# A change to a kernel

A Trainium2 kernel in raw Bass. Each change is traced through the code before it is run; then its result is given, and at the end why.

## The inputs

From the reference program:

~~~python
D_MODEL = 1024
BATCH = 1
SEQ = 512
DEPTH = 1
NSA_HEADS = 16
NSA_KV_GROUPS = 2
NSA_HEADS_PER_GROUP = NSA_HEADS // NSA_KV_GROUPS
NSA_HEAD_DIM = 64
CMP_BLOCK = 32
CMP_STRIDE = 16
CMP_HIDDEN = 256
SLC_BLOCK = 64
SLC_TOPN = 16
WINDOW = 512
Q_BLOCK = 128
ROPE_THETA = 500000.0
ROPE_DIM = NSA_HEAD_DIM // 4
FORCED_SCORE = 1.0e4
RET_HEADS = 8
RET_KEY_DIM = 64
RET_VAL_DIM = 128
RET_CHUNK = 128
RET_ROPE_THETA = 10000.0
D_FF = 2816
EPS = 1e-6
GN_EPS = 1e-5
NEG_INF = -1e30
NSA_Q_W = NSA_HEADS * NSA_HEAD_DIM
NSA_KV_W = NSA_KV_GROUPS * NSA_HEAD_DIM
NSA_GATE_W = 3 * NSA_HEADS
RET_QK_W = RET_HEADS * RET_KEY_DIM
RET_V_W = RET_HEADS * RET_VAL_DIM
IN_WIDTHS = (NSA_Q_W, NSA_KV_W, NSA_KV_W, NSA_KV_W, NSA_KV_W, NSA_KV_W, NSA_KV_W,
             NSA_GATE_W, RET_QK_W, RET_QK_W, RET_V_W, RET_V_W, 2 * D_MODEL)
D_IN = sum(IN_WIDTHS)
CHUNK = 64
D_MIX = D_MODEL
DIFF_HEADS = 4
DIFF_QK_DIM = 64
DIFF_V_DIM = 2 * DIFF_QK_DIM
DIFF_WIDTH = DIFF_HEADS * DIFF_V_DIM
def setup_inputs(seed=0):
    out = dict(first_inputs(seed))
    for name, value in second_inputs(seed + 1).items():
        if name != "x":
            out[name + "_2"] = value
    return out
def setup_inputs(seed=0):
    import zlib
    import numpy as np
    out = dict(_drawn_inputs(seed))
    spreads = {}
    factors = {'ffn1_norm': 5.458,
     'mix_norm': 4.074,
     'cmp_pos_emb': 3.727,
     'ret_gn_gain': 8.0,
     'ffn2_norm': 7.522,
     'final_norm': 2.933,
     'rel_bias_2': 3.162,
     'ada_b_2': 4.879,
     'norm_g_2': 3.673,
     'diff_q_norm_2': 8.0,
     'diff_k_norm_2': 8.0,
     'diff_lambda_2': 5.944,
     'diff_sub_norm_2': 4.576,
     'mla_q_a_norm_2': 8.0,
     'mla_kv_a_norm_2': 8.0,
     'w_uq_2': 3.551,
     'w_uk_2': 3.914,
     'mla_q_norm_2': 8.0,
     'mla_k_norm_2': 8.0}
    for name, (base, spread) in spreads.items():
        noise = np.random.default_rng([zlib.crc32(name.encode()), seed]).standard_normal(out[name].shape)
        drawn = base * np.exp(spread * noise) if base else spread * noise
        out[name] = __import__('jax').numpy.asarray(drawn.astype(out[name].dtype))
    for name, factor in factors.items():
        out[name] = (out[name] * factor).astype(out[name].dtype)
    return out
~~~

## The kernel

This version passes the check below. Parts that the changes do not touch are left out, as marked.

~~~python
from contextlib import ExitStack
import math
import numpy as np
import concourse.bass as bass
from concourse import mybir
F32 = mybir.dt.float32
F32R = mybir.dt.float32r
BF16 = mybir.dt.bfloat16
I32 = mybir.dt.int32
ALU = mybir.AluOpType
ACT = mybir.ActivationFunctionType
AX = mybir.AxisListType.X
P = 128
S = 512
# ... lines 15 to 23 left out
HEADS = 16
GROUPS = 2
DH = 64
NCMP = (S - 32) // 16 + 1
NCP = 32
NROW = 2 * NCP
# ... lines 30 to 42 left out
C_ID, C_ONE = 0, 128
C_COSN, C_SINN, C_COSR, C_SINR = (256 + 512 * i for i in range(4))
C_SWAP, C_CAUS, C_CM01, C_CADD = (2304 + 128 * i for i in range(4))
C_PERM = C_CADD + 128
# ... lines 47 to 49 left out
C_END = C_HALF + 256
# ... lines 51 to 54 left out
G_EPS2, G_ROOT, G_OUT = 120, 0, 8
N_VEC = 96
def constants():
# ... lines 58 to 64 left out
    for b in (0, 64):
        for i in range(8):
            c[b + i + 8, C_SWAP + b + i] = 1.0
            c[b + i, C_SWAP + b + i + 8] = 1.0
    t = np.arange(S, dtype=np.float32)
    for half, rot, theta, cc, cs in ((8, 16, 500000.0, C_COSN, C_SINN), (32, 64, 10000.0, C_COSR, C_SINR)):
# ... lines 71 to 78 left out
    c[:, C_CAUS:C_CAUS + P] = np.where(k[None, :] <= k[:, None], 0.0, NEG)
    for j in range(NT):
        q = j * P + np.arange(P)
        seen = np.zeros((P, NCP), np.float32)
        seen[:, :NCMP] = (16 * np.arange(NCMP)[None, :] + 31) <= q[:, None]
        c[:, C_CM01 + j * NCP:C_CM01 + (j + 1) * NCP] = seen
        c[:, C_CADD + j * NCP:C_CADD + (j + 1) * NCP] = np.where(seen > 0, 0.0, NEG)
# ... lines 86 to 97 left out
def build(nc, A, out):
    ctx = ExitStack()
    with ctx:
        ctx.enter_context(nc.allow_non_contiguous_dma(reason="short vectors of one number a feature"))
        names = {}
        def sem(name):
            if name not in names:
                names[name] = ctx.enter_context(nc.semaphore(name))
            return names[name]
        base = [16512]
        def at(name, shape, dt, offset=None):
            size = int(np.prod(shape[1:])) * 4
            if offset is None:
                offset = base[0]
                base[0] += (size + 31) // 32 * 32
            assert offset + size <= 229344, (name, offset + size)
            return nc.alloc_sbuf_tensor_at(name, shape, dt, offset=offset)
        cst = at("cst", [P, C_END], F32)
        col = at("col", [P, G_END], F32)
# ... lines 117 to 125 left out
        KB = 1024
# ... lines 127 to 145 left out
        rsf = at("rsf", [P, S], F32, ARENA + 78 * KB)
# ... lines 147 to 149 left out
        vrow = at("vrow", [N_VEC, P], F32, ARENA + 16 * KB)
        a_hi = at("a_hi", [P, KD, S], F32R, ARENA)
        a_lo = at("a_lo", [P, KD, S], F32R, ARENA + 16 * KB)
        N0 = ARENA + 32 * KB
        qT = at("qT", [P, KD, S], F32, N0)
        kv_c = at("kv_c", [P, 2, S], F32, N0 + 16 * KB)
        kv_s = at("kv_s", [P, 2, S], F32, N0 + 20 * KB)
        kz = at("kz", [P, 2, GROUPS, S], F32, N0 + 24 * KB)
        mask = at("mask", [P, S], F32, N0 + 32 * KB)
        vtok = at("vtok", [P, NT, 256], F32, N0 + 40 * KB)
        gates = at("gates", [P, NT, 48], F32, N0 + 44 * KB)
        T3 = at("T3", [P, 2, 16, NROW], F32, ARENA)
        w1 = at("w1", [P, 16, 256], F32, ARENA + 8 * KB + 256)
        w1v = [at(f"w1v{i}", [P, n, 256], F32, o) for i, (n, o) in enumerate(((8, ARENA + 84 * KB), (4, ARENA + 80 * KB), (4, N0 + 34 * KB)))]
        hid = at("hid", [P, 256], F32, ARENA + 25 * KB)
        posT = at("posT", [P, 2, 16], F32, ARENA + 25 * KB)
        pos_tok = at("pos_tok", [16, P], F32, ARENA + 26 * KB + 64)
        gl = [at(f"gl{i}", [P, 256], F32, ARENA + (27 + i) * KB) for i in range(2)]
        hidT = at("hidT", [P, 2, 2, GROUPS, NCP], F32, ARENA + 29 * KB)
# ... lines 169 to 175 stand in the diff
        sstat = at("sstat", [P, 3, HEADS], F32, N0 + 38 * KB)
        kct = [at(f"kct{i}", [P, GROUPS, NCP], F32, N0 + 38 * KB + 512 + 256 * i) for i in range(2)]
        Pm = [at(f"Pm{i}", [P, 2, S], F32, ARENA + (80 + 4 * i) * KB) for i in range(2)]
        PTm = [at(f"PTm{i}", [P, 2, S], F32, ARENA + (88 + 4 * i) * KB) for i in range(2)]
        rq = at("rq", [P, 4, S], F32, N0)
        rk = at("rk", [P, 4, S], F32, N0 + 8 * KB)
        rv = at("rv", [P, NT, 1024], F32, N0 + 16 * KB)
        dec = [at(f"dec{i}", [P, S], F32, N0 + (40 + 2 * i) * KB)[:, :] for i in range(2)] + [cst[:, C_COSN:C_COSN + S], cst[:, C_SINN:C_SINN + S]]
        rS = [at(f"rS{i}", [P, S], F32, N0 + (44, 46, 36, 38)[i] * KB) for i in range(4)]
        rsum = at("rsum", [P, NT, 4], F32, ARENA + 98 * KB)
        rstd = at("rstd", [P, S], F32, N0 + 38 * KB)
        rinv = at("rinv", [P, S], F32, N0 + 44 * KB)
        ro = at("ro", [P, RH, S], F32, ARENA + 80 * KB)
        r_hi = at("r_hi", [P, KD, S], F32R, N0)
        r_lo = at("r_lo", [P, KD, S], F32R, N0 + 16 * KB)
        rout = at("rout", [P, S], F32, N0 + 36 * KB)
        rsil = [at(f"rsil{i}", [P, S], F32, N0 + (32, 34, 40, 42)[i] * KB) for i in range(4)]
        m_hi = at("m_hi", [P, KD, S], F32R, ARENA + 64 * KB)
        m_lo = at("m_lo", [P, KD, S], F32R, ARENA + 80 * KB)
        sg = [cst[:, C_COSN:C_COSN + S], cst[:, C_SINN:C_SINN + S]]
        mixed, mt = cst[:, C_COSR:C_COSR + S], cst[:, C_SINR:C_SINR + S]
# ... lines 197 to 217 left out
        rs_rows = [at("rs_rows0", [P, S], F32R, 16512 + 4 * C_SWAP), at("rs_rows1", [P, S], F32R, ARENA + 90 * KB)]
        pick = at("pick", [P, 64], F32R, 16512 + 4 * C_PERM)
        pick_wide = at("pick_wide", [P, 2, 4, 64], F32R, ARENA + 68 * KB)
        cosM, sinM = cst[:, C_COSN:C_COSN + S], cst[:, C_SINN:C_SINN + S]
        posb, pen = cst[:, C_COSR:C_COSR + S], cst[:, C_SINR:C_SINR + S]
# ... lines 223 to 250 left out
        bank = [ctx.enter_context(nc.psum_tensor(f"bank{i}", [P, S], F32)) for i in range(4)]
        turned = ctx.enter_context(nc.psum_tensor("turned", [P, 2, S], F32))
        bank += [turned[:, i, :] for i in range(2)]
        bank += [ctx.enter_context(nc.psum_tensor(f"bank{i}", [P, S], F32)) for i in (6, 7)]
        ident = cst[:, C_ID:C_ID + P]
        ones = cst[:, C_ONE:C_ONE + P]
# ... lines 257 to 273 left out
        def ffn_slabs(f):
            wg, wu = rows(A[f + "_w_gate"][0]), rows(A[f + "_w_up"][0])
            wd = rows(A[f + "_w_down"][0])
            for half in range(2):
# ... lines 278 to 281 left out
                if f == "ffn1" and half == 0:
# ... lines 283 to 288 left out
        ffn_slabs("ffn1")
        wi = rows(A["w_in"][0])
# ... lines 291 to 296 left out
        wna, wnr = rows(A["w_branch_nsa"][0]), rows(A["w_branch_ret"][0])
# ... lines 298 to 304 left out
        stage("wout", [cols_slab(rows(A["w_out"][0]), (c, c + 256)) for c in range(0, D, 256)], 8)
        ffn_slabs("ffn2")
        wa, wz = rows(A["ada_w_2"][0]), rows(A["w_in_2"][0])
        stage("cq", [cols_slab(wz, (Z_CQ, Z_CKV)), cols_slab(wz, (Z_CKV, Z_KR), (Z_KR, Z_G), (Z_KR, Z_G))], 4)
        stage("dqa", [cols_slab(wz, (c, c + 256)) for c in range(Z_DQ, Z_DQ + 768, 256)], 6)
        wuq = A["w_uq_2"][0].rearrange("(k p) (h e) -> p k h e", p=P, h=4)
# ... lines 311 to 313 left out
        stage("ukv", [([(0, 1, 0, 512, rows(A["w_uk_2"][0])), (1, 2, 0, 512, rows(A["w_uv_2"][0]))], 2, 512)], 8)
        stage("dv", [cols_slab(wz, (c, c + 256)) for c in range(Z_DV, Z_CQ, 256)], 8)
        stage("zg", [cols_slab(wz, (Z_G + c, Z_G + c + 256)) for c in (512, 768, 0, 256)], 8)
        wo2 = rows(A["w_out_2"][0])
# ... lines 318 to 354 left out
        VECS = [(g, rows_of(v)) for g, v in (
            (G_F1, A["ffn1_norm"][0]), (G_MIX, A["mix_norm"][0]), (G_F2, A["ffn2_norm"][0]), (G_FIN, A["final_norm"]),
            (G_N2, A["norm_g_2"][0]), (G_C, A["c_2"][0]), (G_ADAB, A["ada_b_2"][0]), (G_QA, A["mla_q_a_norm_2"][0]),
            (G_KVA, A["mla_kv_a_norm_2"][0]), (G_SUB, A["diff_sub_norm_2"][0]),
            (G_QN, A["mla_q_norm_2"][0, 0:128]), (G_KN, A["mla_k_norm_2"][0, 0:128]))]
        VECS += [(G_GN, A["ret_gn_gain"][0]), (G_LAM + 4, rows_of(A["mla_q_a_norm_2"][0]))]
        HALF_VECS = [(G_DQ, row_of(A["diff_q_norm_2"][0])), (G_DK, row_of(A["diff_k_norm_2"][0])),
                     (G_QP, row_of(A["mla_q_norm_2"][0, 128:192])), (G_KP, row_of(A["mla_k_norm_2"][0, 128:192])),
                     (G_LAM, A["diff_lambda_2"][0])]
        N_VEC_DMAS = len(VECS) - 1 + 2 * len(HALF_VECS)
# ... lines 365 to 395 left out
        def _(sp):
            def load(dst, src, name):
                sp.dma_start(dst, src).then_inc(sem(name), 16)
            def load_x(half):
                q = slice(half * D // 2, (half + 1) * D // 2)
                for t in range(NT):
                    load(xin[:, t, q], A["x"][0, t * P:(t + 1) * P, q], f"xin_landed{half}")
# ... lines 403 to 421 left out
            load(cst[:, 0:2 * P], A["consts"][:, 0:2 * P], "ident_landed")
            load_x(0)
            load_x(1)
            for s, (parts, kt, w) in enumerate(slabs):
                for tile in late.get(s - 4, []):
                    swap_halves(*tile)
                if s == 2:
                    for g, v in VECS[1:]:
                        load(vrow[g:g + v.shape[0], :], v, "vec_landed")
                    for g, v in HALF_VECS:
                        for r0 in (0, 64):
                            load(vrow[g:g + v.shape[0], r0:r0 + 64], v, "vec_landed")
                    load(cst[:, 2 * P:], A["consts"][:, 2 * P:], "const_landed")
# ... lines 435 to 445 left out
                if 3 <= s < 19:
                    i = s - 3
                    if i >= 3:
                        sp.wait_ge(sem("ada_used"), i - 2)
                    load(ada_w[i % 3][:, :], wa[:, i // 2, 1536 * (i % 2):1536 * (i % 2) + 1536], f"ada_landed{i % 3}")
                if s == first_slab["qk"] + 1:
                    sp.wait_ge(acc_full, first_acc["qk"])
# ... lines 453 to 460 stand in the diff
                    for buf in w1v:
                        n = buf.shape[1]
                        load(buf[:, :, :], A["cmp_v_w1"][0].rearrange("(c p) n -> p c n", p=P)[:, c0:c0 + n, :], "cmp_landed")
                        c0 += n
                if s == first_slab["zg"] + 1:
                    for i in range(2):
                        sp.wait_ge(sem(f"bias_stored{i}"), 128)
                    for h in range(4):
                        for t in range(NT):
# ... lines 470 to 473 left out
                            load(bias[:, t, :], bias_dram[h, t * P:(t + 1) * P, :], f"bias_landed{t}")
                if s == first_slab["ffn1_up1"] + 3:
                    sp.wait_ge(sem("ada_used"), 16)
                    for i in range(2):
                        load(gate_b[32 * i:32 * i + 1, :], A["ada_b_2"][0:1, 2 * D + S * i:2 * D + S * i + S], "gate_b_landed")
                if s == first_slab["ffn1_down1"] + 4:
                    sp.wait_ge(sem("mod_rows_ready"), 3)
                    for j in range(6):
                        q = 32 * (j % 4)
                        load(mod_dram[j * S:(j + 1) * S].rearrange("(o n) -> o n", o=1), mod_rows[j // 4][q:q + 1, :], "mod_stored")
                if s == first_slab["ffn1_down1"] + 6:
                    sp.wait_ge(sem("mod_stored"), 16 * 6)
                    load(mod_turn[:, :], mod_dram[0:2 * D].rearrange("(k p) -> k p", p=P), "mod_landed")
                if s == first_slab["zg"] + 2:
                    sp.wait_ge(sem("nm_ready"), attended(U0 + 19))
                    load(gate_row[:, :], mod_dram[2 * D:3 * D].rearrange("(o n) -> o n", o=1).broadcast_to([P, D]), "gate_landed")
                for pair, at_slab in enumerate((first_slab["rv"], first_slab["rv"], first_slab["rg"], first_slab["rg"] + 1)):
                    if s == at_slab:
# ... lines 492 to 495 left out
                        for h in (2 * pair, 2 * pair + 1):
                            load(dec[h % 4], A["decay"][h], f"dec_landed{h % 4}")
                if s == first_slab["ffn2_up0"] + 2:
                    sp.wait_ge(acc_full, first_acc["ffn2_up0"])
                    load(posi[:, :], A["positions_2"][0:1, :].broadcast_to([P, S]), "pos_landed")
                    load(poci[:, :], A["positions_2"][0].rearrange("(t p) -> p t", p=P), "pos_landed")
                    load(rbt[:, :], A["rel_bias_2"], "pos_landed")
# ... lines 503 to 512 left out
        def _(pool):
# ... lines 514 to 523 left out
            def low_part(h, i):
                own, other = (slice(64 * e, 64 * e + 64) for e in (h % 2, 1 - h % 2))
# ... lines 526 to 532 left out
                elif i == 2:
                    ins = pool.tensor_sub(q_rope[h][other, :], qm[own, 4 + h // 2, :], q_rope[h][own, :])
# ... lines 535 to 557 left out
        sum_row = lambda r: cst[:, C_Z1 + 31 - r:C_Z1 + 63 - r]
        sum_pair = lambda r: cst[:, C_Z2 + 30 - 2 * r:C_Z2 + 62 - 2 * r]
        sum_rope = cst[:, C_ZK - 4:C_ZK + 28]
        wide_bank = lambda n: bank[4] if n < 3 else bank[6 + (n - 3) % 2] if n < 11 else bank[5 - 2 * (n - 11)] if n < 13 else bank[5] if n < 21 else bank[4 + (n - 21) % 2]
        @block.scalar
        def _(act):
# ... lines 564 to 574 left out
            def split_quarter(i):
# ... lines 576 to 579 left out
                own = slice(i * slabs[s][1] * slabs[s][2] // 4, (i + 1) * slabs[s][1] * slabs[s][2] // 4)
                ins = act.activation(w_hi[s % 2][:, own], w_raw[s % 2][:, own], ACT.Copy)
# ... lines 582 to 619 left out
            def deviation(n):
                act.wait_ge(sem("nmm"), n + 1)
                if n:
                    act.wait_ge(sem("rs_ready"), n)
                act.activation((std, std, std_w, rsf)[n][:, :], bank[5][:, :], ACT.Sqrt, bias=col[:, G_EPS:G_EPS + 1], scale=1.0 / D).then_inc(sem("nstd"), 1)
# ... lines 625 to 630 stand in the diff
                else:
                    act.wait_ge(sem("gmm"), 1)
                    act.activation(std[:, :], bank[4][:, :], ACT.Sqrt, bias=col[:, G_EPS2:G_EPS2 + 1], scale=1.0 / D).then_inc(sem("token_std"), 1)
                deviation(n)
# ... lines 635 to 645 left out
            def norm_sqrt(sums, batch, parts, scale, bias=None):
# ... lines 647 to 650 left out
                ins = act.activation(std[parts, :], bank[5][parts, :], ACT.Sqrt, bias=bias, scale=scale)
                tick(ins, "sstd")
            act.dma_start(vrow[G_F1:G_F1 + KD, :], VECS[0][1]).then_inc(sem("f1_landed"), 16)
# ... lines 654 to 680 left out
            act.activation(xstat[:, 1, :], xstat[:, 0, :], ACT.Sqrt, bias=col[:, G_EPS:G_EPS + 1], scale=1.0 / D).then_inc(sem("nstd"), 1)
# ... lines 682 to 710 left out
            def prepare(i):
# ... lines 712 to 718 left out
                if i == 17:
                    act.wait_ge(sem("root_in"), 1)
                    act.activation(col[:, G_ROOT:G_ROOT + KD], col[:, G_ROOT:G_ROOT + KD], ACT.Sqrt).then_inc(sem("root_ready"), 1)
            ffn("ffn1", 1)
# ... lines 723 to 742 left out
            def evac(u, n, maps):
# ... lines 744 to 746 left out
                act.activation(PTm[u % 2][:, 0:maps, 0:n], turned[:, 0:maps, 0:n], ACT.Copy).then_inc(sem("pt_evac"), 1)
            def exps1(u):
# ... lines 749 to 753 left out
                act.wait_ge(sem("cmp_in"), t + 1)
# ... lines 755 to 790 left out
            def rg(i, a):
# ... lines 792 to 796 left out
                if i == 2:
                    act.wait_ge(sem("r_sums"), 1)
                    act.activation(rstd[:, :], bank[4][:, :], ACT.Sqrt, bias=col[:, G_GNEPS:G_GNEPS + 1], scale=1.0 / P).then_inc(sem("r_std"), 1)
# ... lines 800 to 875 left out
            def high_part(h, i):
                own = slice(64 * (h % 2), 64 * (h % 2) + 64)
# ... lines 878 to 945 left out
        def _(pe):
# ... lines 947 to 1021 left out
            def widen(batch, quarter, row, n=1):
# ... lines 1023 to 1029 left out
                if n == 1:
                    c = 32 * (quarter % 2) + row
                    tick(pe.matmul(wide_bank(j)[:, :], pick[:, c:c + 1].to_broadcast([P, P]), rs_rows[quarter // 2][:, :], start=True, stop=True), "wide_full")
                    return
                for i in range(2):
                    c = 32 * quarter + row + i
                    ins = pe.matmul(wide_bank(j)[64 * i:64 * i + 64, :], ident[r, c:c + 1].to_broadcast([32, 64]), rs[r, :], start=True, stop=True)
# ... lines 1037 to 1039 left out
            pe.transpose(bank[6][:, 0:KD], vrow[G_F1:G_F1 + KD, :], ident[0:KD, 0:KD]).then_inc(sem("cols_full"), 1)
            def keep_clock(o, n):
                for _ in range(n):
                    pe.transpose(o[:, 0:P], ident, ident)
            for k in range(KD):
# ... lines 1045 to 1050 left out
                for t in range(NT):
                    ins = pe.transpose(o[:, t * P:(t + 1) * P], xin[:, t, k * P:(k + 1) * P], ident)
# ... lines 1053 to 1077 left out
                    close_acc(ins)
            def token_std():
                pe.wait_ge(sem("x_inv"), 1)
                pe.wait_ge(sem("x_out"), 1)
# ... lines 1082 to 1087 stand in the diff
                        if f == "ffn1" and half + m == 0:
                            opening_tiles()
                            continue
                        wh, wl = use_slab()
                        if f == "ffn2" and half == 0 and m == 3:
# ... lines 1093 to 1096 left out
                            pe.matmul(bank[4][:, 0:4], cst[0:32, C_PERM:C_PERM + P], rbt[:, :], start=True, stop=True)
                            pe.matmul(bank[4][:, 4:8], ident[0:32, 31:32].to_broadcast([32, P]), rbt[:, :], start=True, stop=True).then_inc(sem("dcol_full"), 1)
                        if half == 0 and m == 0:
                            first_tiles(wh, wl, ((0, slice(0, P)), (KD, slice(0, P))), (h_hi, h_lo), ("h_ready", 8 * n))
# ... lines 1101 to 1110 stand in the diff
                        for j in range(6):
                            q = 32 * (j % 4)
                            ins = pe.matmul(bank[7 - j // 4][q:q + 32, :], ones[:, 0:32], ada_sum[:, j * S:(j + 1) * S], start=True, stop=True)
                        ins.then_inc(sem("ada_full"), 1)
                    for m in range(KD):
                        wh, wl = use_slab()
                        hid0 = (0 if f == "ffn1" else KF) + half * HALF_F
                        feature_tile(wh, wl, 0, HALF_F, slice(0, P), (u_hi, u_lo), ready=("hid_ready", hid0) if m == 0 else None)
            ffn("ffn1", 0)
            pe.wait_ge(sem("const_landed"), 16)
            for i in range(6):
# ... lines 1122 to 1126 left out
                for j in range(2):
# ... lines 1128 to 1134 left out
                    if m == 3:
                        pe.wait_ge(sem("mod_landed"), 16)
                        pe.wait_ge(sem("rst_ready"), 1)
                        pe.transpose(bank[7][:, 32:48], mod_turn[:, :], ident[0:16, 0:16]).then_inc(sem("mod_full"), 1)
                    if m == 5:
                        pe.wait_ge(sem("pos_tok_landed"), 16)
                        pe.wait_ge(sem("rst_ready"), 1)
                        pe.transpose(bank[6][:, 0:16], pos_tok[:, :], ident[0:16, 0:16]).then_inc(sem("posT_full"), 1)
            a0 = acc_at[0]
            for half in range(2):
                wh, wl = use_slab()
                for t in range(NT):
                    if half == 0:
                        pe.wait_ge(acc_free, a0 + t - 3)
                    tokens = slice(t * P, (t + 1) * P)
                    for k in range(4):
                        ins = mm3(bank[(a0 + t) % 4][:, 0:304], (h_hi[:, 4 * half + k, tokens], h_lo[:, 4 * half + k, tokens]),
# ... lines 1152 to 1158 stand in the diff
                    w = w1[:, c, :] if i == 0 else w1v[0][:, c, :] if c < 8 else w1v[c // 4 - 1][:, c % 4, :]
                    ins = pe.matmul(bank[7][64 * i:64 * i + NROW, 0:256], T3[:, i, c, :], w, start=first, stop=last)
                return ins
            def turn_hidden():
                pe.wait_ge(sem("hid_cmp_ready"), 1)
                for c in range(2):
                    ins = pe.transpose(bank[7][:, 256 + c * P:256 + c * P + P], hid[:, c * P:(c + 1) * P], ident)
                ins.then_inc(sem("hidT_full"), 1)
            def compressed():
# ... lines 1168 to 1173 stand in the diff
                                        w2[:, 1, c, 0:64], start=c == 0, stop=c == 1)
                ins.then_inc(sem("cmp_kv"), 1)
            def scores(u):
                hp, t, br = UNITS[u]
                if u >= 2:
                    pe.wait_ge(sem("p_exp"), u - 1)
                if hp is None:
                    pe.wait_ge(sem("rope_done"), 11)
                    for m in range(8):
                        ins = pe.matmul(bank[2 * (u % 2)][:, 2 * m * NCP:2 * (m + 1) * NCP], qT[:, m, t * P:(t + 1) * P],
# ... lines 1184 to 1192 left out
            def turn(u, blocks, maps):
# ... lines 1194 to 1196 left out
                for i in range(maps):
                    if i:
                        pe.wait_ge(sem("p1_ready"), attended(u))
                    for b in range(blocks):
                        ins = pe.transpose(bank[4 + i][:, b * P:(b + 1) * P], Pm[u % 2][:, i, b * P:(b + 1) * P], ident)
                ins.then_inc(sem("pt_full"), 1)
            def turn1(u):
# ... lines 1204 to 1209 left out
                for j in range(4):
                    ins = pe.transpose(bank[4][:, j * P:(j + 1) * P], sc[t % 2][:, 4 * j:4 * j + 4, :], ident)
                ins.then_inc(sem("pt_full"), 1)
            def values(u):
# ... lines 1214 to 1227 left out
                if u in FULL_AT:
# ... lines 1229 to 1231 left out
                    for t in range(NT):
                        for e in range(2):
                            h = 2 * hp + e
                            ins = pe.matmul(place(e, t), vcz[:, h % 4, hp // 4, :], pTc[:, t, h // 4, :], start=False, stop=t == NT - 1)
# ... lines 1236 to 1249 left out
            for u in range(U0):
# ... lines 1251 to 1262 left out
                        ins = compress(c, last=c == 15)
                    if u == 1:
                        ins.then_inc(sem("cmp_hid"), 1)
                if u == 3:
# ... lines 1267 to 1275 stand in the diff
                if i:
                    wh, wl = use_slab()
                for j in range(i == 0, 2):
                    feature_tile(wh, wl, 0, KD, slice(j * P, (j + 1) * P), (h_hi, h_lo))
# ... lines 1280 to 1326 left out
            def r_spread(half):
# ... lines 1328 to 1330 left out
                for q in range(4):
                    r = slice(32 * q, 32 * q + 32)
                    c = 32 * q + half
                    ins = pe.matmul(bank[4 + q][:, :], ident[r, c:c + 1].to_broadcast([32, P]), rinv[r, :], start=True, stop=True)
# ... lines 1335 to 1603 left out
        def _(dve):
            def done(ins, name="dve_seq"):
                dve.wait_ge(sem(name), tick(ins, name))
# ... lines 1607 to 1616 left out
            def weights_low(quarter=None):
# ... lines 1618 to 1622 left out
                if quarter is not None and quarter < 3:
                    own = slice(quarter * n // 4, (quarter + 1) * n // 4)
# ... lines 1625 to 1627 left out
                if quarter is not None:
                    own = slice(3 * n // 4, n)
                    dve.tensor_sub(w_lo[s % 2][:, own], w_raw[s % 2][:, own], w_hi[s % 2][:, own]).then_inc(s_lo, 1)
# ... lines 1631 to 1642 left out
            def add_square(n, k):
                s_, t_ = (sq_w, sqsum_w) if n == 2 else (sq, sqsum)
                dve.wait_ge(sem("dve_seq"), count.get("dve_seq", 0))
# ... lines 1646 to 1718 left out
            dve.wait_ge(sem("cols_full"), 1)
# ... lines 1720 to 1734 left out
                done(dve.tensor_copy(x[:, k, :], bank[k][:, :]), "x_out")
# ... lines 1736 to 1738 left out
                done(dve.tensor_copy(x[:, k, :], bank[k][:, :]), "x_out")
            dve.wait_ge(sem("nmm"), 1)
            done(dve.tensor_copy(rsx[:, :], bank[5][:, :]), "rs_ready")
            dve.wait_ge(sem("cols_full"), 2)
            done(dve.tensor_copy(col[:, KD:N_VEC], bank[7][:, KD:N_VEC]), "cols_ready")
            def modulate(i):
# ... lines 1745 to 1748 left out
                if i >= 2:
                    dve.wait_ge(sem("ada_used"), i - 1)
                    tick(dve.scalar_tensor_tensor(half, ada_w[i % 3][:, :], sc_f[:, i // 2:i // 2 + 1], half, ALU.mult, ALU.add), "ada_used")
                else:
                    tick(dve.tensor_scalar(half, ada_w[i % 3][:, :], sc_f[:, 0:1], None, ALU.mult), "ada_used")
            def prepare(m):
# ... lines 1755 to 1762 left out
                if m == 1:
# ... lines 1764 to 1767 left out
                    done(dve.tensor_scalar(lim, lim, 64.0, None, ALU.add))
                if m == 2:
                    a0, a1, a2, a3 = (z[:, :] for z in ang)
                    done(dve.tensor_scalar(a0, posb, cst[:, C_MISC + 1:C_MISC + 2], None, ALU.mult))
                    done(dve.tensor_scalar(a1, a0, 1.0 / (2 * math.pi), None, ALU.mult))
                    done(dve.tensor_scalar(a1, a1, 12582912.0, None, ALU.add))
                    done(dve.tensor_scalar(a1, a1, 12582912.0, None, ALU.subtract))
                    for part in TURN:
                        done(dve.scalar_tensor_tensor(a0, a1, -part, a0, ALU.mult, ALU.add))
                    done(dve.tensor_scalar(a1, a0, math.pi / 2, None, ALU.add))
# ... lines 1778 to 1782 left out
                if m == 3:
                    for q in range(4):
                        r = slice(32 * q, 32 * q + 32)
                        done(dve.tensor_scalar(thr[r, :], posb[r, q:S:4], cst[r, C_MISC:C_MISC + 1], None, ALU.add))
                if m == 4:
# ... lines 1788 to 1790 left out
                    for q in range(4):
                        r = slice(32 * q, 32 * q + 1)
                        done(dve.scalar_tensor_tensor(dsig[r, :], bank[4][r, 4:8], 0.5, dsig[r, :], ALU.mult, ALU.add))
                    done(dve.memset(wf[:, :], 0.0))
                    done(dve.memset(wsig[:, :], 0.0))
                    done(dve.tensor_scalar(tsig[:, :], thr[:, :], -1.0, 0.5, ALU.mult, ALU.add))
# ... lines 1797 to 1806 left out
                if m == 6:
                    done(dve.tensor_mul(col[:, G_ROOT:G_ROOT + KD], col[:, G_FIN:G_FIN + KD], col[:, G_FIN:G_FIN + KD]))
                    done(dve.tensor_scalar(col[:, G_ROOT:G_ROOT + KD], col[:, G_ROOT:G_ROOT + KD], EPS, None, ALU.add), "root_in")
                    done(dve.tensor_mul(col[:, G_OUT:G_OUT + KD], col[:, G_FIN:G_FIN + KD], col[:, G_MOD + 8:G_MOD + 16]), "gain_out")
                    done(dve.memset(col[:, G_EPS2:G_EPS2 + 1], EPS * EPS), "gain_out")
# ... lines 1812 to 1827 left out
            def ffn(f, n):
                for half in range(2):
                    for m in range(HALF_F):
# ... lines 1831 to 1842 left out
                        if f == "ffn1" and half == 0:
                            modulate(m)
                    if f == "ffn1" and half:
# ... lines 1846 to 1850 left out
                    for m in range(KD):
                        free(dve.scalar_tensor_tensor(x[:, m, :], take()[:, :], 0.5, x[:, m, :], ALU.mult, ALU.add))
# ... lines 1853 to 1859 left out
                        if f == "ffn1" and half == 0 and HALF_F + m < 16:
                            modulate(HALF_F + m)
                    freed()
            ffn("ffn1", 1)
            dve.wait_ge(sem("const_landed"), 16)
            token_scale(1)
            cosN, sinN = cst[:, C_COSN:C_COSN + S], cst[:, C_SINN:C_SINN + S]
# ... lines 1867 to 1869 left out
            def rope_key(i):
                rope(kv_s[:, i, :], cosN, sinN,
                     [(kz[64 * e:64 * e + 64, i, g, :], (64 * g, 64 * g + 64)) for g in range(GROUPS) for e in range(2)])
            for j in range(12):
# ... lines 1874 to 1880 left out
                if j == 5:
                    dve.wait_ge(sem("mod_full"), 1)
                    done(dve.tensor_add(col[:, G_MOD:G_MOD + 16], bank[7][:, 32:48], col[:, G_ADAB:G_ADAB + 16]))
                    done(dve.scalar_tensor_tensor(col[:, G_MOD + 8:G_MOD + 16], col[:, G_MOD + 8:G_MOD + 16], 1.0, col[:, G_N2:G_N2 + 8], ALU.add, ALU.mult), "mod_ready")
                if 1 <= j <= 8:
                    rope(qT[:, j - 1, :], cosN, sinN, [(qT[:, j - 1, :], (0, P))])
                if j == 7:
                    dve.wait_ge(sem("posT_full"), 1)
                    for g in range(GROUPS):
                        for odd in range(2):
                            done(dve.tensor_copy(posT[64 * g:64 * g + 64, odd, :], bank[6][64 * odd:64 * odd + 64, 0:16]))
                if j >= 8 and j < 10:
                    i = j - 8
                    for g in range(GROUPS):
                        for odd in range(2):
                            q = slice(64 * g, 64 * g + 64)
                            tokens = kv_c[q, i, :].rearrange("p (n c two) -> p two c n", c=8, two=2)[:, odd, :, :]
                            for late in range(2):
                                blocks = T3[64 * odd:64 * odd + 64, i, 8 * late:8 * late + 8, NCP * g:NCP * g + NCMP]
                                place = posT[q, odd, 8 * late:8 * late + 8].unsqueeze(2).to_broadcast([64, 8, NCMP])
                                tick(dve.tensor_add(blocks, tokens[:, :, late:late + NCMP], place), "T3_ready")
# ... lines 1902 to 1907 stand in the diff
                dve.wait_ge(sem("gates_ready"), t + 1)
# ... lines 1909 to 1918 stand in the diff
                done(dve.tensor_mul(gl[0][:, :], hid[:, :], hid[:, :]))
                done(dve.tensor_scalar(gl[0][:, :], gl[0][:, :], 0.044715, 1.0, ALU.mult, ALU.add))
                done(dve.tensor_mul(gl[0][:, :], gl[0][:, :], hid[:, :]), "gelu_in")
            def gelu_out():
                dve.wait_ge(sem("gelu_tanh"), 1)
                done(dve.scalar_tensor_tensor(hid[:, :], gl[1][:, :], 1.0, hid[:, :], ALU.add, ALU.mult), "hid_cmp_ready")
            def hidden_rows():
                dve.wait_ge(sem("hidT_full"), 1)
                for i in range(2):
                    turned = bank[7][:, 256:512].rearrange("p (c i g n) -> p c i g n", c=2, i=2, g=2)[:, :, i, :, 0:NCMP]
                    done(dve.tensor_scalar(hidT[:, :, i, :, 0:NCMP], turned, 0.5, None, ALU.mult), "dve_seq" if i else "hidT_ready")
            def hidden_copies():
                for j in range(4):
                    done(dve.tensor_copy(hrep[:, :, :, j, :], hidT[:, :, 1, :, :]), "hidT_ready")
            def compressed_rows():
                dve.wait_ge(sem("cmp_kv"), 1)
# ... lines 1935 to 1947 stand in the diff
                    done(dve.tensor_add(kcz[r, e, :, 0:NCMP], a[r], b[r]), "rope_done" if e else "dve_seq")
# ... lines 1949 to 1961 stand in the diff
                dve.wait_ge(sem("p_exp"), u + 1)
                if t == 0:
                    done(dve.tensor_mul(s_, s_, cst[:, C_CM01:C_CM01 + n].unsqueeze(1).to_broadcast([P, HEADS, n])))
                done(dve.reduce_sum(sstat[:, 1, :], s_, AX))
                if t == 0:
                    done(dve.tensor_scalar(sstat[:, 1, :], sstat[:, 1, :], 1e-20, None, ALU.max))
                done(dve.reciprocal(sstat[:, 2, :], sstat[:, 1, :]))
                done(dve.tensor_mul(sstat[:, 2, :], sstat[:, 2, :], gates[:, t, 0:48:3]))
                done(dve.tensor_mul(s_, s_, sstat[:, 2, :].unsqueeze(2).to_broadcast([P, HEADS, n])), "cmp_p")
            def neg_scores(u, i, cols, add, scale, j=0):
                s_, m = score_bank(u)[i][:, cols], 8 * j + 2 + i
                return dve.tensor_tensor_reduce(s_, s_, add, -scale, 3.0e38, ALU.add, ALU.min, mstat[:, u % 2, m:m + 1])
            def peaks(u):
# ... lines 1975 to 1983 left out
                for j, (t, _, cols) in enumerate(parts):
                    neg_scores(u, 0, cols, mask[:, S - (t + 1) * P:S], SCALE, j)
                if front is not None:
                    sums(front, 2)
                for j, (t, _, cols) in enumerate(parts):
                    ins = neg_scores(u, 1, cols, mask[:, S - (t + 1) * P:S], SCALE, j)
# ... lines 1990 to 2010 left out
            for u in range(U0):
# ... lines 2012 to 2036 left out
                if u == 2:
                    gelu_out()
                if u == 6:
                    for i in range(2):
# ... lines 2041 to 2047 stand in the diff
            weights_low()
            cosR, sinR = cst[:, C_COSR:C_COSR + S], cst[:, C_SINR:C_SINR + S]
            def rope_r(j):
                r = (rq, rk)[j // 4][:, j % 4, :]
# ... lines 2052 to 2059 left out
            def centre(i):
# ... lines 2061 to 2064 left out
                tick(dve.scalar_tensor_tensor(v, rsum[:, t, :].unsqueeze(2).to_broadcast([P, 4, P]), -1.0 / P, v, ALU.mult, ALU.add), "rv_ready")
# ... lines 2066 to 2156 left out
            def low_part(h, i):
                own, other = (slice(64 * e, 64 * e + 64) for e in (h % 2, 1 - h % 2))
# ... lines 2159 to 2163 left out
                elif i == 2:
                    ins = dve.tensor_sub(q_rope[h][other, :], qm[own, 4 + h // 2, :], q_rope[h][own, :])
# ... lines 2166 to 2168 left out
            def evacuate(dst, t=None):
# ... lines 2170 to 2181 left out
                if slot == 3:
                    dve.wait_ge(sem("nstd"), 4)
                    done(dve.reciprocal(rsf[:, :], rsf[:, :]))
# ... lines 2185 to 2236 left out
            def peaks2(v):
# ... lines 2238 to 2241 left out
                add = hidden[t] if kind else bias[:, t, :]
# ... lines 2243 to 2255 left out
                tick(dve.tensor_scalar(eps_sum(v), sum0, P * EPS, sum0, ALU.mult, ALU.mult), "dve_seq")
# ... lines 2257 to 2352 left out
~~~

## The check

Each version is built for the chip and then run in the instruction-level simulator with its race detector on. The run must end, and the outputs must be finite and agree with the reference within bounds. A version can fail by a data race, a semaphore race, a deadlock, NaN or inf, wrong values, a read of memory that it has not written, or a refusal by the build. The simulator fills memory that was never written with NaN and refuses most reads of bytes that still belong to an earlier tile.

## Change 1, to the kernel above

~~~diff
--- before.py
+++ after.py
@@ -169,7 +169,6 @@
         w2 = at("w2", [P, 2, 2, 128], F32, ARENA + 30 * KB)
         hrep = at("hrep", [P, 2, GROUPS, 4, NCP], F32, N0 + 20 * KB)
         kcz = at("kcz", [P, 2, GROUPS, NCP], F32, N0 + 45 * KB)
-        kcr = at("kcr", [P, GROUPS, NCP], F32, N0 + 45 * KB + 512)
         vcz = at("vcz", [P, 4, GROUPS, DH], F32, ARENA + 78 * KB)
         pTc = at("pTc", [P, NT, 4, P], F32, N0 + 16 * KB)
         sc = [at(f"sc{i}", [P, HEADS, NCP], F32, N0 + (34 + 2 * i) * KB) for i in range(2)]
@@ -453,8 +452,10 @@
                     load(pos_tok[:, :], A["cmp_pos_emb"][0].rearrange("(c j) d -> c (j d)", j=2), "pos_tok_landed")
                     load(w1[:, :, :], A["cmp_k_w1"][0].rearrange("(c p) n -> p c n", p=P), "cmp_landed")
                     for i, n2 in enumerate(("cmp_k_w2", "cmp_v_w2")):
-                        for dup in range(2):
+                        for dup in range(2 - i):
                             load(w2[:, i, :, 64 * dup:64 * dup + 64], A[n2][0].rearrange("(c p) n -> p c n", p=P), "cmp_landed")
+                    for at_row, row, n in ((0, 8, 8), (8, 0, 8), (16, 16, 48)):
+                        load(w2[:, 1, :, 64 + at_row:64 + at_row + n], A["cmp_k_w2"][0][:, row:row + n].rearrange("(c p) n -> p c n", p=P), "cmp_landed")
                 if s == first_slab["qk"] + 3:
                     sp.wait_ge(sem("rs_ready"), 2)
                     c0 = 0
@@ -625,6 +626,8 @@
             def big_norm(n):
                 if n < 3:
                     high(n, KD - 1)
+                else:
+                    act.activation(rsf[:, 0:1], col[:, G_EPS2:G_EPS2 + 1], ACT.Sqrt)
                 square(n, KD - 1)
                 if n < 3:
                     split_next()
@@ -1082,6 +1085,9 @@
                 for t in range(NT):
                     ins = pe.matmul(bank[5][:, t * P:(t + 1) * P], xstat[:, 2, t:t + 1].to_broadcast([P, P]), ident, start=t == 0, stop=t == NT - 1)
                 ins.then_inc(sem("nmm"), 1)
+                pe.wait_ge(sem("x_out"), 4)
+                pe.wait_ge(sem("vec_landed"), 16 * N_VEC_DMAS)
+                pe.transpose(bank[7][:, 0:N_VEC], vrow[:, :], ident[0:N_VEC, 0:N_VEC]).then_inc(sem("cols_full"), 1)
             def ffn(f, n):
                 for half in range(2):
                     for m in range(HALF_F):
@@ -1101,10 +1107,6 @@
                             big_norm(n)
                             continue
                         feature_tile(wh, wl, 0, KD, slice(0, P), (h_hi, h_lo), between=token_std if f == "ffn1" and half == 0 and m == 1 else None)
-                        if f == "ffn1" and half == 0 and m == 1:
-                            pe.wait_ge(sem("x_out"), 4)
-                            pe.wait_ge(sem("vec_landed"), 16 * N_VEC_DMAS)
-                            pe.transpose(bank[7][:, 0:N_VEC], vrow[:, :], ident[0:N_VEC, 0:N_VEC]).then_inc(sem("cols_full"), 1)
                         feature_tile(wh, wl, KD, KD, slice(0, P), (h_hi, h_lo))
                     if f == "ffn1" and half:
                         pe.wait_ge(sem("ada_used"), 16)
@@ -1152,7 +1154,7 @@
                                   (wh[:, k, :], wl[:, k, :]), half == 0 and k == 0, half == 1 and k == 3)
                     if half:
                         close_acc(ins)
-            pe.wait_ge(sem("cmp_landed"), 16 * 8)
+            pe.wait_ge(sem("cmp_landed"), 16 * 10)
             pe.wait_ge(sem("T3_ready"), 17)
             def compress(c, first=False, last=False):
                 for i in range(2):
@@ -1168,6 +1170,9 @@
                 pe.wait_ge(sem("hidT_ready"), 5)
                 for c in range(2):
                     pe.matmul(bank[7][:, 0:64], w2[:, 0, c, :], hidT[:, c, 0, :, :], start=c == 0, stop=c == 1)
+                for c in range(2):
+                    for e in range(2):
+                        pe.matmul(bank[7][64 * e:64 * e + 64, 64:128], w2[:, 1, c, 64:128], hidT[:, c, 0, :, :], start=c == 0, stop=c == 1)
                 for g in range(GROUPS):
                     for c in range(2):
                         ins = pe.matmul(bank[7][:, 128 + 64 * g:192 + 64 * g], hrep[:, c, g, :, :],
@@ -1267,9 +1272,6 @@
                     turn_hidden()
                 if u == 6:
                     compressed()
-                if u == 7:
-                    pe.wait_ge(sem("kcr_ready"), 1)
-                    pe.matmul(bank[7][:, 0:64], cst[:, C_SWAP:C_SWAP + P], kcr[:, :, :], start=True, stop=True).then_inc(sem("cmp_swap"), 1)
             values(U0 - 1)
             close_acc(split_tile(o, wh, wl, range(2, KD)))
             for i in range(4):
@@ -1902,6 +1904,10 @@
                     if i:
                         tick(dve.memset(T3[:, :, :, NCMP:NROW:NCP], 0.0), "T3_ready")
                 if j == 11:
+                    done(dve.memset(hidT[:, :, :, :, :], 0.0))
+                    done(dve.memset(vcz[:, :, :, :], 0.0))
+                    done(dve.memset(mask[:, 0:S - P], 0.0))
+                    done(dve.tensor_copy(mask[:, S - P:S], cst[:, C_CAUS:C_CAUS + P]))
                     rope_key(0)
             rope_key(1)
             for t in range(NT):
@@ -1909,10 +1915,6 @@
                 scale_rows(vtok[:, t, :], t, 256)
             freed()
             weights_low()
-            done(dve.memset(hidT[:, :, :, :, :], 0.0))
-            done(dve.memset(vcz[:, :, :, :], 0.0))
-            done(dve.memset(mask[:, 0:S - P], 0.0))
-            done(dve.tensor_copy(mask[:, S - P:S], cst[:, C_CAUS:C_CAUS + P]))
             def gelu_in():
                 dve.wait_ge(sem("cmp_hid"), 1)
                 done(dve.tensor_copy(hid[:, :], bank[7][:, 0:256]))
@@ -1935,13 +1937,11 @@
                 for j in range(4):
                     q = slice(32 * j, 32 * j + 32)
                     done(dve.tensor_copy(vcz[q, j, :, :], bank[7][q, 128:256].rearrange("p (g d) -> p g d", g=2)))
-                done(dve.tensor_copy(kcr[:, :, :], bank[7][:, 0:64].rearrange("p (g n) -> p g n", g=2)), "kcr_ready")
             def compressed_rope():
                 ends = [cst[:, c + 31:c + S:16].unsqueeze(1).to_broadcast([P, GROUPS, NCMP]) for c in (C_COSN, C_SINN)]
-                turned = bank[7][:, 0:64].rearrange("p (g n) -> p g n", g=GROUPS)[:, :, 0:NCMP]
+                own, turned = (bank[7][:, 64 * i:64 * i + 64].rearrange("p (g n) -> p g n", g=GROUPS)[:, :, 0:NCMP] for i in range(2))
                 a, b = (z[:, :, 0:NCMP] for z in kct)
-                done(dve.tensor_mul(a, kcr[:, :, 0:NCMP], ends[0]))
-                dve.wait_ge(sem("cmp_swap"), 1)
+                done(dve.tensor_mul(a, own, ends[0]))
                 done(dve.tensor_mul(b, turned, ends[1]))
                 for e in range(2):
                     r = slice(64 * e, 64 * e + 64)
@@ -1949,13 +1949,15 @@
             def cmp_peaks(u, t):
                 n = 8 * t + 8
                 s_ = sc[t % 2][:, :, 0:n]
-                add = cst[:, C_CADD + t * NCP:C_CADD + t * NCP + n].unsqueeze(1).to_broadcast([P, HEADS, n])
+                n0 = max(0, 8 * t - 1)
+                add = cst[:, C_CADD + t * NCP + n0:C_CADD + t * NCP + n].unsqueeze(1).to_broadcast([P, HEADS, n - n0])
                 dve.wait_ge(sem("s_full"), u + 1)
                 if t >= 2:
                     dve.wait_ge(sem("pt_full"), UNITS.index((None, t - 2, None)) + 1)
-                done(dve.tensor_add(s_, bank[2 * (u % 2)][:, :].rearrange("p (h n) -> p h n", h=HEADS)[:, :, 0:n], add))
-                done(dve.reduce_max(sstat[:, 0, :], s_, AX))
-                done(dve.tensor_sub(s_, s_, sstat[:, 0, :].unsqueeze(2).to_broadcast([P, HEADS, n])), "cmp_in")
+                in_bank = bank[2 * (u % 2)][:, :].rearrange("p (h n) -> p h n", h=HEADS)
+                done(dve.tensor_add(in_bank[:, :, n0:n], in_bank[:, :, n0:n], add))
+                done(dve.reduce_max(sstat[:, 0, :], in_bank[:, :, 0:n], AX))
+                done(dve.tensor_sub(s_, in_bank[:, :, 0:n], sstat[:, 0, :].unsqueeze(2).to_broadcast([P, HEADS, n])), "cmp_in")
             def cmp_weigh(u, t):
                 n = 8 * t + 8
                 s_ = sc[t % 2][:, :, 0:n]
@@ -2041,7 +2043,6 @@
                         done(dve.memset(sc[i][:, :, :], 0.0))
                 if u == 7:
                     compressed_rows()
-                if u == 8:
                     compressed_rope()
             pair_high(7)
             pair_low(7)
~~~

### Trace

Step 1. The diff, hunk by hunk.
- `kcr` is deleted (N0+45 KB+512).
- SP: the duplicate load of `cmp_v_w2` goes. Three loads fill `w2[:, 1, :, 64:128]` from `cmp_k_w2`, on `cmp_landed`.
- ACT `big_norm(3)`: a one-column Sqrt from `col[:, G_EPS2]` into `rsf[:, 0:1]`.
- PE: the `vrow` transpose into bank 7 (`cols_full`) moves from after the first tile of m == 1 into `token_std`.
- PE: the `cmp_landed` target goes from 16 * 8 to 16 * 10.
- PE `compressed`: four matmuls into bank 7 columns 64:128. The `cmp_swap` matmul and its `kcr_ready` wait go.
- DVE: memsets of `hidT`, `vcz` and `mask`, and the causal copy, move to j == 11.
- DVE `compressed_rows` loses `kcr`. `compressed_rope` reads bank 7 directly and runs at u == 7.
- DVE `cmp_peaks`: adds in PSUM over columns n0:n only.

Step 2. `cmp_landed` by count. `w1` gives 1, `range(2 - i)` gives 2 + 1 = 3, the new loop gives 3, and `w1v` gives 3, for 10 in all. The PE wait is 160, the full total, so no partial count can pass for a finished DMA. The destinations are columns 64:72, 72:80 and 80:128 of `w2[:, 1]`; v holds 0:64. They are disjoint, and every column is written once. The source slice `[256, n]` rearranges to `[128, 2, n]`, matching the destination. The 32-byte runs are slow, not illegal, and the context allows non-contiguous access.

Step 3. Does anything still need the second copy of `cmp_v_w2`? The printed v matmul uses `w2[:, 1, c, 0:64]` and the k matmul `w2[:, 0, c, :]`. Neither reads the reused half.

Step 4. Are the permuted columns the old swap? `c[b + i + 8, C_SWAP + b + i] = 1.0` gives out[b+i] = in[b+i+8], and the next line the reverse. Weight columns 8:16 at position 0 and 0:8 at position 8 give the same rows 0..15. Rows 16..63 differ: the old matrix gave 0, the new weights give the key itself. The product with `C_SINN` then matters, and it must be 0 there. The table is generated with `rot` 16 and half 8, so an identity rotation above row 16 has sine 0; the filling lines 71 to 78 are left out. With finite keys the product is 0 in that case.

Step 5. New matmuls: output `bank[7][64e:64e+64, 64:128]`, stationary [128, 64], moving [128, 64], all F32. Order: (c0,e0) start, (c0,e1) start, (c1,e0), (c1,e1). Two groups are open at once in one bank. The Trainium skill's PSUM page says `first_mm` clears the bits of the whole bank, but only in the quadrants written. e0 owns partitions 0–63 and e1 owns 64–127, so neither loses its partial sum. The preceding k group over columns 0:64 has already stopped, and cleared bits leave its data. The v groups follow on columns 128:256, each closed before the next. The old contents of columns 64:128 were the compress hidden values; `gelu_in` copied them out before `hidT_ready` could reach 5. `cmp_kv` sits on the last v matmul, which completes after the four new ones because matmuls complete in program order.

Step 6. DVE at u == 7: `compressed_rows` waits `cmp_kv` 1, then `compressed_rope` multiplies `own` (PSUM) by `ends[0]` (SBUF), and `turned` likewise. Each instruction has one PSUM input, which is legal. Each write passes through `done`, so `a` and `b` are ready before the add. `kct` at N0+38 KB+512 is clear of `w1v[2]` (N0+34 to 38 KB) and `sstat` (192 bytes). `rope_done` still gets its one increment, after the `vcz` copies; the PE wait of 11 is met sooner. Can the PE overwrite bank 7 under these reads? The only printed PE write that names bank 7 after `compressed` in the loop was the removed swap. Both removed waits, `kcr_ready` and `cmp_swap`, go together with their increments, so no printed wait is stranded.

Step 7. The transpose in `token_std`. `x_inv`, `x_out` 1, the four bank 5 matmuls and the `nmm` increment come first; then `x_out` 4 and `vec_landed` are waited. DVE text places both x copy loops before `dve.wait_ge(sem("nmm"), 1)`, so `x_out` 4 does not hang on `nmm`, which has anyway been incremented. The `vec_landed` loads are queued by SP at s == 2. The old place of the wait was between two tiles of the same slab, so PE had released no more slabs then. What now remains behind the wait is the rest of one feature tile; a cycle would need SP's load at s == 2 to depend on that tile's accumulator. Slab 2 reuses raw buffer 0, whose split is complete before PE finishes its first slab; lines 403 to 421 and 435 to 445 are left out. No printed edge closes the cycle. Bank 7 is emptied by the same `x_out` 4 guard, and the interrupted accumulation is in another bank. `cols_full` still reaches 2 for DVE.

Step 8. The hoisted DVE writes. `hidT` occupies ARENA+29..30 KB, `vcz` 78..80 KB, `mask` 64..66 KB. Candidate older readers: the FFN hidden tiles, `mod_turn`, `pos_tok`. All ffn1 accumulators were taken by DVE before this loop; `mod_full` is waited at j == 5 and `posT_full` at j == 7. `T3` ends at 8 KB, `w1` at 24.25 KB, `w2` starts at 30 KB, and `w1v` lies at 80 KB upward or N0+34 KB: no overlap with the three. `C_CAUS` is covered by `const_landed`. All consumers come later and `T3_ready` stays at 16 + 1 = 17.

Step 9. `cmp_peaks`. For t = 0, n0 = 0 and n = 8: the old range. For t = 2, n = 24 and n0 = 15: query 256 sees 16c + 31 <= 256, so c <= 14, and columns 0..14 have addend 0. For t = 3, n = 32 and n0 = 23: c <= 22 is seen by all, and column 31 receives NEG. The values are unchanged. In-place F32 in PSUM with one SBUF operand is legal, and `done` orders add, max and subtract. Bank 2 * (u % 2) is held until `p_exp` u - 1, and ACT's exp waits `cmp_in`, now placed on the last PSUM read. `sc` is written only after the `pt_full` wait.

Step 10. The `rsf` warm-up. Is `G_EPS2` written and ordered? DVE's memset follows `root_in`, so that wait alone does not cover it; `prepare(6)` is inside ffn2, while squares 0..6 of n = 3 need x tiles that DVE produces in the second half's down phase. ACT passing those would order the memset, though the square waits and the call order are left out. For the destination, `vcz` and `m_hi` are older owners whose PE readers finished long before. Whether the ffn2 hidden tiles reach ARENA+78 KB is in left-out lines; 44 KB for hi and lo does not by itself reach there. `deviation(3)` later overwrites all of `rsf` on the same engine, before `nstd` 4 lets DVE read.

Step 11. Weighing. No certain fault appears. The riskiest new access is ACT's early touch of `rsf` and `G_EPS2`; a race there would be the first suspect. Next comes the sine of rows 16 and up. The two open groups in bank 7 close by their separate quadrants. The forecast is a pass.

Verdict before the run: it passes the check (chance of passing: 80 in 100).

### Result

The version passed the check. It also gave the right result on a Trainium2 chip.

## Why change 1 passed

A near version failed with a data race:

~~~text
PsumBankConflict: PSUM bank conflict (core 0): PE WRITE(bank7) and the earlier DVE READ(bank7) both use PSUM bank 7, partitions 0-31, and nothing orders them: the earlier instruction is DVE instruction #385 and engine PE is only synchronized with DVE instructions through #384.
Prior Instruction I-13016 : DVE TensorCopy wait:S[kcr_ready]>=1 out=[dt.float32@vcz_118_set:[[512, 32], [1, 128]]] in=[dt.float32@bank7_set+128:[[512, 32], [1, 128]]]  update:S[dve_seq]++1
[cut]
~~~

From that version to this one (the hunks that bear on the fault; 4 others are left out):

~~~diff
--- before.py
+++ after.py
@@ -1170,4 +1171,7 @@
                 for c in range(2):
                     pe.matmul(bank[7][:, 0:64], w2[:, 0, c, :], hidT[:, c, 0, :, :], start=c == 0, stop=c == 1)
+                for c in range(2):
+                    for e in range(2):
+                        pe.matmul(bank[7][64 * e:64 * e + 64, 64:128], w2[:, 1, c, 64:128], hidT[:, c, 0, :, :], start=c == 0, stop=c == 1)
                 for g in range(GROUPS):
                     for c in range(2):
@@ -1269,7 +1273,4 @@
                 if u == 6:
                     compressed()
-                if u == 7:
-                    pe.wait_ge(sem("kcr_ready"), 1)
-                    pe.matmul(bank[7][:, 0:64], cst[:, C_SWAP:C_SWAP + P], kcr[:, :, :], start=True, stop=True).then_inc(sem("cmp_swap"), 1)
             values(U0 - 1)
             close_acc(split_tile(o, wh, wl, range(2, KD)))
@@ -1934,5 +1935,4 @@
             def compressed_rows():
                 dve.wait_ge(sem("cmp_kv"), 1)
-                done(dve.tensor_copy(kcr[:, :, :], bank[7][:, 0:64].rearrange("p (g n) -> p g n", g=2)), "kcr_ready")
                 for j in range(4):
                     q = slice(32 * j, 32 * j + 32)
@@ -1940,8 +1940,7 @@
             def compressed_rope():
                 ends = [cst[:, c + 31:c + S:16].unsqueeze(1).to_broadcast([P, GROUPS, NCMP]) for c in (C_COSN, C_SINN)]
-                turned = bank[7][:, 0:64].rearrange("p (g n) -> p g n", g=GROUPS)[:, :, 0:NCMP]
+                own, turned = (bank[7][:, 64 * i:64 * i + 64].rearrange("p (g n) -> p g n", g=GROUPS)[:, :, 0:NCMP] for i in range(2))
                 a, b = (z[:, :, 0:NCMP] for z in kct)
-                done(dve.tensor_mul(a, kcr[:, :, 0:NCMP], ends[0]))
-                dve.wait_ge(sem("cmp_swap"), 1)
+                done(dve.tensor_mul(a, own, ends[0]))
                 done(dve.tensor_mul(b, turned, ends[1]))
                 for e in range(2):
~~~

The easiest place to break was bank 7 after `compressed()`. DVE's `compressed_rows` and `compressed_rope` read it while PE runs ahead. This version keeps it right by having PE compute the half-swapped key inside `compressed()`: `pe.matmul(bank[7][64 * e:64 * e + 64, 64:128], ...)` precedes the v matmul that carries `cmp_kv`. DVE waits `cmp_kv` before any of these reads, and the u == 7 write by PE is gone.

The near version shows what that prevents. There the copy into `kcr` came first and raised `kcr_ready`, and the `vcz` copies followed. PE waited only `kcr_ready` before writing `bank[7][:, 0:64]`. The message names the first `vcz` copy, DVE #385, reading at bank7+128 on partitions 0-31, with PE ordered only through #384, likely the `kcr` copy. Disjoint columns do not help: the message counts the bank and partitions, and the Trainium skill's PSUM page says to guard by bank and quadrant.

The kernel before change 1 has the same lines and is safe because its `kcr` copy stands after the `vcz` copies, each completed through `done`. The page makes such an overlap a hardware error; the near version on a chip is not run.

The trace in hindsight. Step 6 decided it: it asked whether PE can overwrite bank 7 under DVE's reads and found the swap to be the only printed later write in that loop that names bank 7. Step 11 nevertheless ranked the `rsf` warm-up as the riskiest access, not this one.

Step 9 is false in "`sc` is written only after the `pt_full` wait": that wait stands under `if t >= 2`, so t = 0 and 1 write without it, and the memsets at u == 6 do too.

Steps 4, 7 and 10 rested partly on left-out lines: the sine rows, SP's waits and the squares' order. The pass supports their conclusions for the simulator, and the stated chip run gave the right result.

To carry over. When a PE write into a PSUM bank waits on one DVE read's semaphore, check that this increment follows every other DVE read of the same bank and quadrant that does not itself wait for the write, disjoint columns included, or that another wait covers that read, or that the write is gone.
